# A change to a kernel

A Trainium2 kernel in Tile. Each change is traced through the code before it is run; then its result is given, and at the end why.

## The inputs

From the reference program:

~~~python
D_MODEL = 1024
BATCH = 1
SEQ = 256
DEPTH = 2
GRID_W = 64
CTX_LEN = 256
N_MIXERS = 2
CHUNK = 128
D_FF = 2816
FFN_RES = 0.5
NORM_EPS = 1e-6
N_MOD = 9
M_HEADS = 8
M_DK = D_MODEL // 16
M_DV = D_MODEL // M_HEADS
M_QK = M_HEADS * M_DK
M_V = M_HEADS * M_DV
CONV_W = 5
M_IN = 2 * M_QK + 2 * M_V + 4 * M_HEADS
M_INIT = -1e30
R_HEADS = 4
R_DK = D_MODEL // R_HEADS
R_DV = 2 * R_DK
R_QK = R_HEADS * R_DK
R_V = R_HEADS * R_DV
R_IN = 2 * R_QK + 2 * R_V
ROPE_BASE = 10000.0
N_A = (DEPTH + 1) // 2
N_B = DEPTH // 2
kernel_name = "hybrid_mlstm_retention_macaron_dit"
F32 = jnp.float32
_drawn_inputs = setup_inputs
def setup_inputs(seed: int = 0) -> dict:
    key = jax.random.key(seed)
    ks = jax.random.split(key, 20)
    nrm = lambda k, shape, s: jax.random.normal(k, shape, F32) * s
    x = nrm(ks[0], (BATCH, SEQ, D_MODEL), 1.0)
    c = nrm(ks[1], (BATCH, D_MODEL), 1.0)
    ctx = nrm(ks[2], (BATCH, CTX_LEN, D_MODEL), 1.0)
    c_ctx = nrm(ks[3], (D_MODEL,), 1.0)
    mod_w = nrm(ks[4], (DEPTH, D_MODEL, N_MOD * D_MODEL), 0.5 * D_MODEL ** -0.5)
    mod_b = nrm(ks[5], (DEPTH, N_MOD * D_MODEL), 0.01)
    norm_g = 1.0 + nrm(ks[6], (DEPTH, 3, D_MODEL), 0.01)
    ffn_w13 = nrm(ks[7], (DEPTH, 2, D_MODEL, 2 * D_FF), D_MODEL ** -0.5)
    ffn_w2 = nrm(ks[8], (DEPTH, 2, D_FF, D_MODEL), D_FF ** -0.5)
    m_w_in = nrm(ks[9], (N_A, D_MODEL, M_IN), D_MODEL ** -0.5)
    f_bias = jnp.linspace(3.0, 6.0, M_HEADS, dtype=F32)
    zero_h = jnp.zeros((M_HEADS,), F32)
    m_gate_b = jnp.concatenate([zero_h, f_bias, zero_h, f_bias]) + nrm(ks[10], (N_A, 4 * M_HEADS), 0.1)
    m_conv_w = nrm(ks[11], (N_A, CONV_W, 2 * M_QK), CONV_W ** -0.5)
    m_norm_g = 1.0 + nrm(ks[12], (N_A, M_V), 0.01)
    m_w_out = nrm(ks[13], (N_A, M_V, D_MODEL), M_V ** -0.5)
    r_w_in = nrm(ks[14], (N_B, D_MODEL, R_IN), D_MODEL ** -0.5)
    decay0 = jnp.log(jnp.exp2(5.0 + jnp.arange(R_HEADS, dtype=F32)) - 1.0)
    r_decay = decay0 + nrm(ks[15], (N_B, 2, R_HEADS), 0.05)
    r_norm_g = 1.0 + nrm(ks[16], (N_B, R_V), 0.01)
    r_w_out = nrm(ks[17], (N_B, R_V, D_MODEL), R_V ** -0.5)
    final_g = 1.0 + nrm(ks[18], (D_MODEL,), 0.01)
    return {"x": x, "c": c, "ctx": ctx, "c_ctx": c_ctx, "mod_w": mod_w, "mod_b": mod_b,
            "norm_g": norm_g, "ffn_w13": ffn_w13, "ffn_w2": ffn_w2, "m_w_in": m_w_in,
            "m_gate_b": m_gate_b, "m_conv_w": m_conv_w, "m_norm_g": m_norm_g, "m_w_out": m_w_out,
            "r_w_in": r_w_in, "r_decay": r_decay, "r_norm_g": r_norm_g, "r_w_out": r_w_out,
            "final_g": final_g}
def setup_inputs(seed=0):
    import zlib
    import numpy as np
    out = dict(_drawn_inputs(seed))
    spreads = {}
    factors = {'mod_b': 3.616, 'norm_g': 8.0, 'm_norm_g': 8.0, 'r_norm_g': 8.0, 'final_g': 5.807}
    for name, (base, spread) in spreads.items():
        noise = np.random.default_rng([zlib.crc32(name.encode()), seed]).standard_normal(out[name].shape)
        drawn = base * np.exp(spread * noise) if base else spread * noise
        out[name] = __import__('jax').numpy.asarray(drawn.astype(out[name].dtype))
    for name, factor in factors.items():
        out[name] = (out[name] * factor).astype(out[name].dtype)
    return out
~~~

## The kernel

This version passes the check below. Parts that the changes do not touch are left out, as marked.

~~~python
from contextlib import ExitStack
import numpy as np
import concourse.bacc as bacc
import concourse.bass as bass
import concourse.tile as tile
from concourse import mybir
from concourse.bass_utils import run_bass_kernel_spmd
F32 = mybir.dt.float32
F32R = mybir.dt.float32r
AF = mybir.ActivationFunctionType
ALU = mybir.AluOpType
AX = mybir.AxisListType
PSUM = bass.MemoryType.PSUM
DM = 1024
KT = 8
DFF = 2816
NT = 512
EPS = 1e-6
NEG = -1e30
def shape_consts():
    i = np.arange(128)
    s, t = i[:, None], i[None, :]
    ident = np.eye(128)
    up = (s <= t) * 1.0
    low = (s >= t) * 1.0
    c1 = np.concatenate([ident, up, low], 1).astype(np.float32)
# ... lines 27 to 38 left out
    A = {k: np.asarray(v) for k, v in inputs.items()}
# ... lines 40 to 71 left out
def build(nc, tc, dr, out):
    V, S, G, TE = nc.vector, nc.scalar, nc.gpsimd, nc.tensor
    es = ExitStack()
    def pool(name, bufs=1, st=es, **k):
        return st.enter_context(tc.tile_pool(name=name, bufs=bufs, **k))
    const = pool("const")
    raws = pool("raws", 3)
    wsp = pool("wsp", 4)
# ... lines 80 to 83 left out
    psA = pool("psA", 4, space=PSUM)
    psY = pool("psY", 4, space=PSUM)
    def bankA():
        return psA.tile([128, 512], F32, name="A", tag="A")
    def bankY():
        return psY.tile([128, 512], F32, name="Y", tag="Y")
    def t2k(dtype=F32, n=512):
        return tmp.tile([128, 520], dtype, name="t", tag="t")[:, :n]
    def in_order():
        return tc.manual_schedule(engines={mybir.EngineType.PE})
    def seg(s):
        return slice(s * 256, s * 256 + 256)
    V.memset(fill.tile([128, 24], F32, name="fill"), 0.0)
    V.memset(const.tile([128, 8], F32, name="fill0"), 0.0)
    ident = const.tile([128, 128], F32, name="ident")
    nc.gpsimd.dma_start(out=ident, in_=dr["c1"][:, 0:128])
    ones = const.tile([128, 128], F32, name="ones")
    V.memset(ones, 1.0)
    mhalf = const.tile([128, 16], F32, name="mhalf")
    V.memset(mhalf, -0.5)
    VT = const.tile([128, 72], F32, name="VT")
    sv = ExitStack()
    VB = pool("vb", 1, sv, side="right").tile([128, 192], F32, name="VB")
    XT = const.tile([128, KT, NT], F32, name="XT")
    xh = const.tile([128, KT, NT], F32R, name="xh")
    xl = const.tile([128, KT, NT], F32R, name="xl")
# ... lines 110 to 114 left out
    FG = VT[:, 64:72]
# ... lines 116 to 118 left out
    def split2(src, hi, lo):
        S.activation(out=hi, in_=src, func=AF.Copy)
        def low():
            return V.tensor_tensor(out=lo, in0=src, in1=hi.bitcast(F32), op=ALU.subtract)
        return U["low"].append(low) if "low" in U else low()
    def mm3(ps, l, r, first, last):
        TE.matmul(ps, l[0], r[0], start=first, stop=False)
        TE.matmul(ps, l[0], r[1], start=False, stop=False)
        return TE.matmul(ps, l[1], r[0], start=False, stop=last)
    def rstd_of(ms, n, scale):
# ... lines 129 to 135 stand in the diff
        keep = k in (0, 6, 7)
        sq = nrm.tile([128, 256], F32, name="nacc" if keep else "nsq", bufs=4 if keep else 2)
        S.activation(out=sq, in_=src, func=AF.Square)
        if keep:
            N.setdefault(s, []).append(sq)
        else:
            G.tensor_tensor(out=N[s][0], in0=N[s][0], in1=sq, op=ALU.add)
    def norm_rstd(N, s, ps):
        for t in range(2):
            for i, a in enumerate(N[s]):
                TE.matmul(ps[:, 256 + t:257 + t], a[:, t * 128:(t + 1) * 128], ones[:, 0:1],
                          start=(i == 0), stop=(i == len(N[s]) - 1))
        return rstd_of(ps[:, 256:258], 2, 1.0 / DM)
    def norm_bcast(r, ps):
        for t in range(2):
            TE.matmul(ps[:, t * 128:(t + 1) * 128], r[:, t:t + 1].to_broadcast([128, 128]), ident,
                      start=True, stop=True)
        return ps[:, 0:256]
    def norm_apply(s, l, j, bc, ks=range(KT)):
        for k in ks:
            x, h, lo = XT[:, k, seg(s)], xh[:, k, seg(s)], xl[:, k, seg(s)]
            t = t2k(n=256)
            g_, b_ = GP[l][:, s, j, k:k + 1], MD[l][:, s, 24 * j + k:24 * j + k + 1]
            if k % 2:
                V.tensor_tensor(out=t, in0=x, in1=bc, op=ALU.mult)
                u = t2k(n=256)
                S.activation(out=u, in_=t, func=AF.Identity, scale=g_, bias=b_)
                split2(u, h, lo)
            else:
                V.scalar_tensor_tensor(out=t, in0=x, scalar=g_, in1=bc, op0=ALU.mult, op1=ALU.mult)
                S.activation(out=h, in_=t, func=AF.Identity, bias=b_)
                V.scalar_tensor_tensor(out=lo, in0=t, scalar=b_, in1=h.bitcast(F32), op0=ALU.add, op1=ALU.subtract)
    def norm_seg(N, s, l, j, steps=False):
        ps = bankA() if s == 0 else bankY()
        r = []
        def sums():
            r.append(norm_rstd(N, s, ps))
        def rest():
            norm_apply(s, l, j, norm_bcast(r[0], ps))
        if steps:
# ... lines 176 to 181 stand in the diff
    def mods_finish(l, ns, ws):
        for n in ns[::2]:
            j, e = n // 6, n // 2 % 3
            for w in ws:
                m = MD[l][:, w, n * 4:n * 4 + 8]
                if e == 1:
                    V.scalar_tensor_tensor(out=GP[l][:, w, j], in0=m, scalar=1.0,
                                           in1=NG[:, (l * 3 + j) * 8:(l * 3 + j) * 8 + 8], op0=ALU.add, op1=ALU.mult)
                if e == 2:
                    V.tensor_scalar(out=GT[l][:, w, j], in0=m, scalar1=(1.0 if j == 1 else 0.5), scalar2=None,
                                    op0=ALU.mult)
    def mod_pieces(groups, mp):
        pieces = [(l, g, f) for l, g in groups for f in range(g[0] * 4, g[-1] * 4 + 4)]
        raw = {}
        def need(l, f):
            return (1,) if l == 1 and f >= 40 else (0, 1)
        def load(i):
            l, g, f = pieces[i]
            raw[i] = mp["r"].tile([128, DM], F32, name="mr", tag="mr")
            nc.sync.dma_start(out=raw[i], in_=dr["mod_t"][l, f * 128:(f + 1) * 128, :])
        def add(i):
# ... lines 203 to 206 left out
            for w in need(l, f):
                V.tensor_tensor_reduce(out=mp["j"], in0=raw[i], in1=mp["c"][:, w], scale=1.0,
# ... lines 209 to 213 left out
        def piece(i):
            def fn(W):
                with tc.issue_after(state["lo"].ins):
# ... lines 217 to 219 left out
    def spread(res, extra, marks):
        mixed, done = [], 0
        for i, r in enumerate(res):
            mixed.append(r)
# ... lines 224 to 230 left out
    def ffn(l, which, segs, groups, on_tile, on_seg, first="seg"):
# ... lines 232 to 236 left out
        P = {}
        res = []
# ... lines 239 to 241 left out
        def start(W):
            if groups:
                mp["r"] = pool("mr", 3, st)
                if first == "k":
                    mp["c"], mp["j"] = U["mc"], U["mj"]
                else:
                    mp["c"] = mc = pool("mc", 1, st).tile([128, 2, DM], F32, name="mc")
                    mp["j"] = pool("mj", 1, st).tile([128, DM], mybir.dt.bfloat16, name="mj")
                    nc.gpsimd.dma_start(out=mc.rearrange("p w k -> p (w k)"), in_=dr["cc"].to_broadcast([128, 2 * DM]))
                    for w in range(2):
                        S.activation(out=mc[:, w], in_=mc[:, w], func=AF.Silu)
            P["g"] = pool("g", 12, st)
            P["s"] = pool("s", 4, st)
        if first != "k":
            res.append((start, None, None))
        parts = ((0, 10), (10, 12))
        for d0, nd in parts:
            for p in range(d0, d0 + nd, 2):
                sv = {}
                for ab in range(2):
                    col = ab * DFF + p * 128
                    src = w13[:, col:col + 256].rearrange("(k p) c -> p k c", p=128)
                    def half(W, hf, p=p, ab=ab, sv=sv, cols=None, mid=True):
                        if hf == 0 and ("ps", ab) not in sv:
                            sv["ps", ab] = {m: bankY() if first == "k" and p == 2 and ab == 0 else bankA() for m in range(2)}
                        ps = sv["ps", ab]
# ... lines 268 to 271 left out
                        for k, m in order:
                            mm3(ps[m][:, b:e], [W(i, k)[:, m * 128:(m + 1) * 128] for i in range(2)],
                                (xh[:, k, b:e], xl[:, k, b:e]), k == 0, k == KT - 1)
                        if hf == 0 and mid:
                            W.mid()
                    def done(p=p, ab=ab, sv=sv):
                        ps = sv["ps", ab]
                        for m in range(2):
                            if ab == 0:
                                sv[m] = P["s"].tile([128, 512], F32, name="s", tag="s")
                                S.activation(out=sv[m][:, a:z], in_=ps[m][:, a:z], func=AF.Silu)
                            else:
                                g = P["s"].tile([128, 512], F32, name="s", tag="s")
                                V.tensor_tensor(out=g[:, a:z], in0=sv[m][:, a:z], in1=ps[m][:, a:z], op=ALU.mult)
# ... lines 286 to 292 left out
                        done()
                    def fn_seg(W, ab=ab, half=half, done=done, sv=sv):
                        sv["W", ab], sv["half", ab], sv["done", ab] = W, half, done
                        for hf in range(2):
                            half(W, hf, cols=(0, 256), mid=ab == 0)
                        if ab:
                            for x in range(2):
                                for hf in range(2):
                                    sv["half", x](sv["W", x], hf, cols=(256, 512), mid=False)
                                if x == 0:
                                    W.mid()
# ... lines 304 to 311 stand in the diff
                            res += [(start, None, None)] + late
                    else:
                        by_seg = p == 0 and first == "seg" and len(segs) > 1
                        res.append((fn_seg, src, "k2n" if ab else "kn") if by_seg else
                                   (fn, src, "kn" if p == 0 and first == "seg" else "k" + narrow))
            ku = [(k, min(4, d0 + nd - k)) for k in range(d0, d0 + nd, 4)]
            fin = d0 == parts[-1][0]
            for mg in range(2):
                Y = {}
                for k0, nk in ku:
# ... lines 322 to 325 left out
                    last = k0 == ku[-1][0]
                    stop = last or (pair and k0 == ku[-3][0])
# ... lines 328 to 342 left out
                    def fn(W, k0=k0, nk=nk, mg=mg, Y=Y, f=f, last=last, fin=fin, stop=stop):
                        if f:
                            Y.update({m: bankY() for m in range(4)})
                        def done(m):
                            for s in segs:
                                accum(mg * 4 + m, Y[m][:, seg(s)], GT[l][:, :, j], s)
                                if fin and last:
                                    on_tile(s, mg * 4 + m)
                        products(W, Y, a, z, k0, nk, f, stop, done, W)
                        if last and fin and mg == 1:
                            on_seg(segs[0])
                    def fn0(W, k0=k0, nk=nk, Y=Y):
                        Y.update({m: bankA() for m in range(4)})
                        Y["W"] = W, k0, nk
                        products(W, Y, 0, 256, k0, nk, True, False, None, W)
                    def fn1(W, k0=k0, nk=nk, Y=Y):
# ... lines 359 to 366 left out
                        Y.update({m: bankY() for m in range(4)})
                        with tc.issue_after(i.ins), in_order():
# ... lines 369 to 372 left out
                    if pair and k0 >= ku[-2][0]:
                        res.append((fn1, src, "k2n") if last else (fn0, src, "kn"))
                    else:
                        res.append((fn, src, "k" + narrow))
        n = len(res)
        if groups:
            ex = mod_pieces(groups, mp)
            own = len(groups[0][1]) * 4 if (l, 6 * j + 4) == (groups[0][0], groups[0][1][0]) else 0
            res = spread(res, ex, [(2, 0)] + [(11, own)] * (own > 0) + [(n - 5, len(ex))])
        res.append((lambda W: st.close(), None, None))
        if first == "k":
            res.append((lambda W: sm.close(), None, None))
        return res
    def logsig(dst, src, n):
        sp = t2k()
        z, w, q, m = [sp[:, i * n:(i + 1) * n] for i in range(4)]
        S.activation(out=z, in_=src, func=AF.Abs)
        S.activation(out=z, in_=z, func=AF.Exp, scale=-1.0)
        V.tensor_scalar(out=w, in0=z, scalar1=2.0, scalar2=None, op0=ALU.add)
        V.reciprocal(out=w, in_=w)
        V.tensor_tensor(out=w, in0=w, in1=z, op=ALU.mult)
        V.tensor_tensor(out=q, in0=w, in1=w, op=ALU.mult)
        V.tensor_scalar(out=z, in0=q, scalar1=1.0 / 15, scalar2=1.0 / 13, op0=ALU.mult, op1=ALU.add)
# ... lines 396 to 398 left out
        V.tensor_tensor(out=z, in0=z, in1=w, op=ALU.mult)
        V.tensor_scalar(out=m, in0=src, scalar1=0.0, scalar2=None, op0=ALU.min)
        V.scalar_tensor_tensor(out=dst, in0=z, scalar=-2.0, in1=m, op0=ALU.mult, op1=ALU.add)
# ... lines 402 to 410 left out
    def mlstm(on_tile, on_seg):
        win = dr["m_in"]
        st = ExitStack()
        res = []
        X = {}
        def start(W):
# ... lines 417 to 422 left out
            wg = t2k(n=256).rearrange("p (k c) -> p k c", k=KT)
            nc.gpsimd.dma_start(out=wg, in_=win[:, 3072:3104].rearrange("(k p) c -> p k c", p=128))
            qk = [p.tile([128, 2, 2, NT], F32, name=f"qk{h}", tag=f"qk{h}") for h in range(2)]
            X["q"], X["k"] = [z[:, 0] for z in qk], [z[:, 1] for z in qk]
# ... lines 427 to 431 left out
            wgh = X["p2"].tile([128, KT, 128], F32R, name="b4", tag="b4")
            wgl = X["p2"].tile([128, KT, 128], F32R, name="b4", tag="b4")
            G.memset(wgh.bitcast(F32), 0.0)
            G.memset(wgl.bitcast(F32), 0.0)
            split2(wg, wgh[:, :, 0:32], wgl[:, :, 0:32])
            X["wg"] = (wgh, wgl)
        res.append((start, None, None))
        def qk(u):
            src = win[:, u * 256:(u + 1) * 256].rearrange("(k p) c -> p k c", p=128)
            def products(W, pp, b, e, mid):
                for hf in range(2):
                    ks = range(hf * 4, hf * 4 + 4)
                    for k, m in ([(k, m) for k in ks for m in range(2)] if e - b == 256 else
                                 [(k, m) for m in range(2) for k in ks]):
                        mm3(pp[m][:, b:e], [W(i, k)[:, m * 128:(m + 1) * 128] for i in range(2)],
                            (xh[:, k, b:e], xl[:, k, b:e]), k == 0, k == KT - 1)
                    if hf == 0 and mid:
                        W.mid()
            def fn(W):
                pp = {m: bankA() for m in range(2)}
                if u == 0:
                    X["first"] = W, pp
                    products(W, pp, 0, 256, True)
                elif u == 2:
# ... lines 456 to 463 stand in the diff
                    products(W, pp, 0, 512, True)
                    conv(u, pp)
            def conv(u, pp):
                for m in range(2):
                    c = u * 2 + m
                    pad = t2k(n=520).rearrange("p (s t) -> p s t", s=2)
                    G.memset(pad[:, :, 0:2], 0.0)
                    G.memset(pad[:, :, 258:260], 0.0)
                    S.activation(out=pad[:, :, 2:258], in_=pp[m].rearrange("p (s t) -> p s t", s=2), func=AF.Copy)
                    cv = t2k()
                    cs = cv.rearrange("p (s t) -> p s t", s=2)
                    V.tensor_scalar(out=cs, in0=pad[:, :, 0:256], scalar1=CW[:, c:c + 1], scalar2=None, op0=ALU.mult)
                    for w in range(1, 5):
                        V.scalar_tensor_tensor(out=cs, in0=pad[:, :, w:w + 256], scalar=CW[:, w * 8 + c:w * 8 + c + 1],
                                               in1=cs, op0=ALU.mult, op1=ALU.add)
                    S.activation(out=X["q" if c < 4 else "k"][c % 4 // 2][:, c % 2, :], in_=cv, func=AF.Silu)
            return (fn, src, "kn" if u == 0 else "k2n" if u == 2 else "k")
        def vo(u):
            Y = {}
            r = []
            for kh in range(2):
                src = win[kh * 512:(kh + 1) * 512, 1024 + u * 512:1024 + (u + 1) * 512].rearrange(
                    "(k p) c -> p k c", p=128)
                def fn(W, kh=kh):
                    if kh == 0:
                        for t in range(4):
                            Y[t] = bankY()
                        if u < 2:
                            if u:
                                X["v"][u] = X["p"].tile([128, 4, 4, 129], F32, name=f"v{u}")
                            G.memset(X["v"][u][:, :, :, 128:129], 1.0)
                        else:
                            X["so"][u - 2] = X["p"].tile([128, 4, 512], F32, name=f"so{u}")
                            ng = X["p"].tile([128, 512], F32, name="ng", tag="ng")
                            nc.gpsimd.dma_start(
                                out=ng, in_=dr["m_ng"][:, (u - 2) * 512:(u - 1) * 512].to_broadcast([128, 512]))
                            G.tensor_scalar(out=ng, in0=ng, scalar1=0.5, scalar2=None, op0=ALU.mult)
                            X["ng"] = ng
                    token_major(W, Y, range(4), kh)
                    for t in range(4):
                        if kh == 1:
                            if u < 2:
                                S.activation(out=X["v"][u][:, t, :, 0:128],
                                             in_=Y[t].rearrange("p (h e) -> p h e", h=4), func=AF.Copy)
                            else:
                                so = X["so"][u - 2][:, t, :]
                                S.activation(out=so, in_=Y[t], func=AF.Tanh, scale=0.5)
                                V.scalar_tensor_tensor(out=so, in0=so, scalar=1.0, in1=X["ng"],
                                                       op0=ALU.add, op1=ALU.mult)
                r.append((fn, src, "k"))
            return r
        def wout(hh, u):
# ... lines 516 to 539 left out
            def fn(W):
                products(W, {m: bankY() for m in range(4)}, u, 0, 512, done((0, 1)), W)
            def fn0(W):
                X["W"] = W
                products(W, {m: bankA() for m in range(4)}, 0, 0, 256, done((0,)), W)
            def fn1(W):
                W0 = X["W"]
                i = products(W, {m: bankA() for m in range(4)}, 1, 0, 256, done((0,)))
                norm = on_seg(0, True)
                with tc.issue_after(i.ins), in_order():
                    products(W0, {m: bankY() for m in range(4)}, 0, 256, 512, done((1,)), among=norm)
                    W.mid()
                    products(W, {m: bankY() for m in range(4)}, 1, 256, 512, done((1,)))
                on_seg(1)
# ... lines 554 to 560 stand in the diff
        res += v3[:1] + [part(intra, 0, 1)] + v3[1:] + [wout(0, 0), part(intra, 1, 1), wout(0, 1)]
        res += [part(fin, 0, 1), part(fin, 1, 1), wout(1, 0), wout(1, 1)]
        res.append((lambda W: st.close(), None, None))
        return res
    def gates(X):
        p = X["p"]
        ps = bankY()
        wgh, wgl = X["wg"]
        for k in range(KT):
            mm3(ps, (wgh[:, k, :], wgl[:, k, :]), (xh[:, k, :], xl[:, k, :]), k == 0, k == KT - 1)
        gr = t2k()
        S.activation(out=gr[:32], in_=ps[:32], func=AF.Identity, bias=X["gb"])
        gb = bankA()
        ps = gb[:, 0:128]
        for t in range(4):
            TE.transpose(ps[:, t * 32:(t + 1) * 32], gr[:32, t * 128:(t + 1) * 128], ident[:32, :32])
        pv = ps.rearrange("p (s c d g) -> p d s g c", s=2, c=2, d=2)
        gt = t2k(n=128)
# ... lines 579 to 585 left out
        ps = gb[:, 128:256]
        TE.matmul(ps[:, 0:32], X["up"], lf[:, 0:32], start=True, stop=True)
        TE.matmul(ps[:, 32:64], X["low"], lf[:, 32:64], start=True, stop=True)
        TE.matmul(ps[0:1, 64:128], ones[:, 0:1], lf, start=True, stop=True)
        b = p.tile([128, 64], F32, name="b")
        V.tensor_copy(out=b, in_=ps[:, 0:64])
        bl = p.tile([1, 64], F32, name="bl")
        V.tensor_copy(out=bl, in_=ps[0:1, 64:128])
        a = p.tile([128, 64], F32, name="a")
        V.tensor_tensor(out=a, in0=ig, in1=b, op=ALU.subtract)
        ps = gb[:, 256:448]
        TE.transpose(ps[:64, 0:128], a, ident)
        cmt = t2k()
        cm = [cmt[:64, 0:256], cmt[:64, 256:512]]
        G.memset(cmt[:64], -3e38)
        V.tensor_copy(out=cm[0][:, 64:192], in_=ps[:64, 0:128])
        al = p.tile([64, 1], F32, name="al")
        V.reduce_max(out=al, in_=cm[0][:, 64:192], axis=AX.X)
        TE.matmul(ps[0:1, 128:192], al, ident[:64, :64], start=True, stop=True)
        alr = p.tile([1, 64], F32, name="alr")
        V.tensor_copy(out=alr, in_=ps[0:1, 128:192])
# ... lines 607 to 625 left out
        ps = gb[:, 0:129]
        TE.matmul(ps[:, 0:128], ones[0:1, :], rows.rearrange("p a r -> p (a r)"), start=True, stop=True)
        TE.matmul(ps[:64, 128:129], rows[:, 0, :], ones[0:1, 0:1], start=True, stop=True)
        mm = p.tile([128, 128], F32, name="mm")
        V.tensor_copy(out=mm, in_=ps[:, 0:128])
        mpc = p.tile([64, 1], F32, name="mpc")
        V.tensor_copy(out=mpc, in_=ps[:64, 128:129])
        nw = t2k(n=256)[:64].rearrange("p (a t) -> p a t", a=2)
        nm = nw[:, 0]
        V.tensor_scalar(out=nm, in0=cmax, scalar1=mpc, scalar2=-1.0, op0=ALU.max, op1=ALU.mult)
        S.activation(out=nw[:, 1], in_=nm, func=AF.Exp, bias=mpc)
# ... lines 637 to 640 left out
        V.tensor_tensor(out=ws, in0=a, in1=mm[:, 64:128], op=ALU.subtract)
        S.activation(out=ws, in_=ws, func=AF.Exp)
        wp = p.tile([128, 64], F32, name="wp")
        V.tensor_tensor(out=wp, in0=mm[:, 0:64], in1=mm[:, 64:128], op=ALU.subtract)
        S.activation(out=wp, in_=wp, func=AF.Exp)
        ps = gb[:, 256:320]
        TE.transpose(ps[:, 0:64], nm, ident[:64, :64])
        em = p.tile([128, 64], F32, name="em")
        V.tensor_tensor(out=em, in0=ps[:, 0:64], in1=b, op=ALU.subtract)
        S.activation(out=em, in_=em, func=AF.Exp)
        X.update(a=a, nwd=nwd, ws=ws, wp=wp, em=em)
    def ktok(X, hh):
        kt = X["p"].tile([128, 4, 256], F32, name="kt", tag="kt")
        for tt in range(2):
            ps = bankA()
            for t in range(2):
                for m in range(2):
                    TE.transpose(ps[:, (t * 2 + m) * 128:(t * 2 + m + 1) * 128],
                                 X["k"][hh][:, m, (tt * 2 + t) * 128:(tt * 2 + t + 1) * 128], ident)
            S.activation(out=kt[:, tt * 2:tt * 2 + 2, :].rearrange("p t c -> p (t c)"), in_=ps, func=AF.Copy)
        X["kt"] = kt
    def states(X, hh):
        kt, v = X["kt"], X["v"][hh]
        for n in range(3):
            for d in range(2):
# ... lines 666 to 668 left out
                kw = t2k(n=256)
# ... lines 670 to 674 left out
                ps = bankA()[:, :258].rearrange("p (i e) -> p i e", i=2)
                for h in range(4):
                    o = (h % 2) * 64
                    TE.matmul(ps[o:o + 64, h // 2, :], kw[:, h * 64:(h + 1) * 64], v[:, t, h, :], start=True, stop=True)
# ... lines 679 to 688 left out
    def intra(X, s, hh):
        q, k, v = X["q"][hh], X["k"][hh], X["v"][hh]
        ti = [slice(s * 256 + c * 128, s * 256 + c * 128 + 128) for c in range(2)]
        sb = [bankA() for _ in range(2)]
        with in_order():
            for i in range(2):
                for c in range(2):
                    for g in range(2):
                        x, o = (i * 2 + c) * 128, g * 64
                        TE.matmul(sb[g][:, x:x + 128], k[o:o + 64, i, ti[c]], q[o:o + 64, i, ti[c]],
# ... lines 699 to 702 left out
        for d in range(2):
# ... lines 704 to 706 left out
            WI = t2k().rearrange("p (i t) -> p i t", i=2)
# ... lines 708 to 712 left out
            G.affine_select(out=E, in_=E, pattern=[[0, 8], [sg, 128]], base=0, channel_multiplier=-sg,
                            compare_op=ALU.is_ge, fill=NEG)
            for x in range(8):
                S.activation(out=E[:, x], in_=E[:, x], func=AF.Exp, bias=X["a"][:, r0 + x:r0 + x + 1])
# ... lines 717 to 722 left out
            for c in range(2):
                n = s * 2 + (c ^ d)
                hv = hs[:, c].rearrange("p (i g) e -> p g i e", g=2)
                pb = [bankA()[:, :258].rearrange("p (i e) -> p i e", i=2) for _ in range(2)]
                with in_order():
                    for g in range(2):
                        for i in range(2):
                            TE.matmul(pb[g][:, i, :], E[:, i * 4 + g * 2 + c], v[:, s * 2 + c, 2 * i + g, :],
                                      start=(i == 0 or n == 0), stop=(n == 0))
                    for i in range(2 * (n > 0)):
                        for g in range(2):
                            o = g * 64
                            TE.matmul(pb[g][:, i, :], WI[o:o + 64, i, c * 128:c * 128 + 128], X["C", d, n - 1][o:o + 64, i],
                                      start=False, stop=(i == 1))
                for g in range(2):
                    dn = small.tile([128, 2], F32, name="dn")
                    S.activation(out=dn, in_=pb[g][:, :, 128], func=AF.Abs)
# ... lines 740 to 742 left out
                    for i in range(2):
                        if d == 0:
                            S.activation(out=hg[:, i, :], in_=pb[g][:, i, 0:128], func=AF.Copy, scale=dn[:, i:i + 1])
# ... lines 746 to 748 left out
    def fin(X, s, hh):
# ... lines 750 to 759 left out
        r = rstd_of(mv[:, :, 1], 8, 1.0)
        nb = small.tile([128, 8], F32, name="nb")
        V.scalar_tensor_tensor(out=nb, in0=mv[:, :, 0], scalar=-1.0, in1=r, op0=ALU.mult, op1=ALU.mult)
        for h in range(8):
# ... lines 764 to 766 left out
            else:
                S.activation(out=hx[:, h, :], in_=hx[:, h, :], func=AF.Identity, scale=r[:, h:h + 1],
                             bias=nb[:, h:h + 1])
        for c in range(2):
            t = s * 2 + c
            hf = hs[:, c].rearrange("p h e -> p (h e)")
            G.tensor_tensor(out=hf, in0=hf, in1=X["so"][hh][:, t, :], op=ALU.mult)
            ps = bankA()
            for h in range(4):
                TE.transpose(ps[:, h * 128:(h + 1) * 128], hs[:, c, h, :], ident)
# ... lines 777 to 779 left out
    def retention(on_tile, on_seg):
        win = dr["r_in"]
        st = ExitStack()
        res = []
        X = {}
# ... lines 785 to 802 left out
        def rope(hl, pe, po):
# ... lines 804 to 808 left out
            G.tensor_tensor(out=dst[:, 0, :], in0=t[0], in1=t[1], op=ALU.subtract)
            t = [t2k(n=256) for _ in range(2)]
            V.tensor_tensor(out=t[0], in0=pe, in1=X["sin"], op=ALU.mult)
            V.tensor_tensor(out=t[1], in0=po, in1=X["cos"], op=ALU.mult)
            G.tensor_tensor(out=dst[:, 1, :], in0=t[0], in1=t[1], op=ALU.add)
            split2(dst, *hl)
        def proj_k(h):
            X[h] = H = {}
            def fn(W):
                H["k"] = pair("k", [128, 2, NT])
                pp = [bankA() for _ in range(2)]
                for b, z in ([(0, 256), (256, 512)] if h == 0 else [(0, 512)]):
                    for hf in range(2):
                        ks = range(hf * 4, hf * 4 + 4)
                        for k, e in ([(k, e) for k in ks for e in range(2)] if h == 0 else
                                     [(k, e) for e in range(2) for k in ks]):
                            mm3(pp[e][:, b:z], [W(i, k)[:, e, :] for i in range(2)],
                                (xh[:, k, b:z], xl[:, k, b:z]), k == 0, k == KT - 1)
# ... lines 827 to 833 left out
        def proj_q(h):
            H = X[h]
            def fn(W):
                H["q"] = [z[:, 16:528].rearrange("p (e t) -> p e t", e=2) for z in pair("q", [128, 576])]
                pp = [bankA() for _ in range(2)]
                for hf in range(2):
                    for e in range(2):
                        for k in range(hf * 4, hf * 4 + 4):
                            mm3(pp[e][:, 0:256], [W(i, k)[:, e, :] for i in range(2)],
                                (xh[:, k, 256:512], xl[:, k, 256:512]), k == 0, k == KT - 1)
# ... lines 844 to 847 left out
        def proj_vg(h, vg):
# ... lines 849 to 852 left out
            for kh in range(2):
                src = win[kh * 512:(kh + 1) * 512, c0 + h * 512:c0 + (h + 1) * 512].rearrange("(k p) c -> p k c", p=128)
                def fn(W, kh=kh):
                    if kh == 0:
# ... lines 857 to 860 left out
                            H["ng"] = X["p2"].tile([128, 512], F32, name="ng", tag="ng")
                            nc.gpsimd.dma_start(
                                out=H["ng"], in_=dr["r_ng"][:, h * 512:(h + 1) * 512].to_broadcast([128, 512]))
                        for t in tt:
                            Y[t] = bankY()
                    token_major(W, Y, tt, kh)
                    for t in tt:
                        if kh == 1:
                            if vg == 0:
                                split2(Y[t], *(z[:, t, :] for z in H["v"]))
                            else:
                                g = H["g"][:, t - 2, :]
                                S.activation(out=g, in_=Y[t], func=AF.Silu)
                                G.tensor_tensor(out=g, in0=g, in1=H["ng"], op=ALU.mult)
                r.append((fn, src, "k"))
            return r
        def decay(h):
            def fn(W):
                D = X["p"].tile([128, 4, 256], F32, name="D", tag="D")
                lg0, lg1 = X["lg"][:, h:h + 1], X["lg"][:, 4 + h:5 + h]
                for i in range(2):
                    t = t2k(n=256)
                    kw0 = dict(bias=X["nl"][:, h:h + 1]) if i else {}
                    kw1 = dict(bias=X["nl"][:, 4 + h:5 + h]) if i else {}
                    S.activation(out=D[:, i, :], in_=X["a0"], func=AF.Exp, scale=lg0, **kw0)
                    S.activation(out=t, in_=X["b0"], func=AF.Exp, scale=lg1, **kw1)
                    G.tensor_tensor(out=D[:, i, :], in0=D[:, i, :], in1=t, op=ALU.add)
                dx = D[:, 2:4, :].rearrange("p a t -> p (a t)")
                t = t2k()
                S.activation(out=dx, in_=X["pos"], func=AF.Exp, scale=lg0)
                S.activation(out=t, in_=X["neg"], func=AF.Exp, scale=lg1)
                G.tensor_tensor(out=dx, in0=dx, in1=t, op=ALU.mult)
                for i in range(2):
                    z = D[:, 2 + i, i * 128:(i + 1) * 128]
                    G.tensor_tensor(out=z, in0=z, in1=ident, op=ALU.add)
                X[h]["D"] = D
            return (fn, None, None)
        def scores(h):
            def fn(W):
# ... lines 900 to 902 left out
                for b in range(2):
                    ps = bankA()
                    with in_order():
# ... lines 906 to 910 left out
                    t = t2k()
# ... lines 912 to 916 left out
        def values(h):
            def fn(W):
                H = X[h]
                H["y"] = {}
                for t in range(2):
                    ps = bankY()
# ... lines 923 to 929 left out
                    r = rstd_of(mv[:, 1:2], 1, 1.0)
# ... lines 931 to 935 left out
        def turn(h):
            def fn(W):
# ... lines 938 to 940 left out
                for t in range(2):
                    ps = bankA()
                    for m in range(4):
                        X["last"] = TE.transpose(ps[:, m * 128:(m + 1) * 128], H["y"][t][:, m * 128:(m + 1) * 128], ident)
# ... lines 945 to 948 left out
        def outp(h):
            r = []
            for u in range(2):
                src = dr["r_out"][h * 512:(h + 1) * 512, u * 512:(u + 1) * 512].rearrange("(k p) c -> p k c", p=128)
                def fn(W, u=u):
                    yh, yl = X[h]["yT"]
                    ps = {m: bankA()[:, :256] for m in range(4)}
# ... lines 956 to 968 left out
                r.append((fn, src, "kn"))
            return r
        def behind(step):
            def fn(W):
                with tc.issue_after(X["last"].ins):
                    step[0](W)
            return (fn,) + step[1:]
        for h in range(4):
            res += [proj_k(h), decay(h), proj_q(h)]
            if h:
                res.append(turn(h - 1))
            v = proj_vg(h, 0)
            g = proj_vg(h, 1)
            res += [v[0], scores(h), v[1]]
            if h:
                o = outp(h - 1)
                res += (g + [values(h), o[0], turn(3), behind(o[1])]) if h == 3 else (o + g + [values(h)])
            else:
                res += g + [values(h)]
        res += outp(3)
        res.append((lambda W: st.close(), None, None))
        return res
    N0, N1, N2, N3, N4, N5, N6 = ({} for _ in range(7))
    s0, sm = ExitStack(), ExitStack()
    U = {}
    def mod_load(k):
        U["w", k] = w = U["pw"].tile([128, KT, 256], F32, name="w", tag="w")
        nc.sync.dma_start(out=w.rearrange("p c f -> p (c f)"), in_=dr["mod_s"][k])
    def first_load(n, h):
        src = steps[wsteps[n]][1]
        if h == 0:
            raw[n] = raws.tile([128, 2048], F32, name="raw", tag="raw")
        nc.sync.dma_start(out=raw[n][:, h * 1024:(h + 1) * 1024].rearrange("p (a b) -> p a b", a=4),
                          in_=src[:, h * 4:h * 4 + 4])
    def mod_sums(k):
        U["m", k] = ps = bankY()
        for c in range(KT):
            g = c % 4 * 32
            TE.matmul(ps[g:g + 32, 0:256], U["sc"][:, c], U["w", k][:, c], start=(c < 4), stop=(c >= 4))
        U["s", k] = sm_ = U["ps2"].tile([128, 256], F32, name="sm", tag="sm")
        S.activation(out=sm_, in_=ps[:, 0:256], func=AF.Copy)
    def mod_turn(k):
        ps = U["m", k]
        for e in range(2):
            TE.matmul(ps[:, 256 + 2 * e:258 + 2 * e], U["s", k][:, e * 128:(e + 1) * 128], CMB, start=True, stop=True)
        V.tensor_scalar(out=MD[0][:, :, k], in0=ps[:, 256:258], scalar1=MB[:, k:k + 1], scalar2=None, op0=ALU.add)
        V.tensor_scalar(out=GP[0][:, :, 0, k], in0=ps[:, 258:260], scalar1=U["mb1"][:, k:k + 1], scalar2=NG[:, k:k + 1],
                        op0=ALU.add, op1=ALU.mult)
    def normed(k, bc, between=None):
        t = t2k()
        for s in range(2):
            V.scalar_tensor_tensor(out=t[:, seg(s)], in0=XT[:, k, seg(s)], scalar=GP[0][:, s, 0, k:k + 1], in1=bc[:, seg(s)],
                                   op0=ALU.mult, op1=ALU.mult)
            U["hi", k] = S.activation(out=xh[:, k, seg(s)], in_=t[:, seg(s)], func=AF.Identity, bias=MD[0][:, s, k:k + 1])
        if between:
            between()
        for s in range(2):
            U["lo", k] = V.scalar_tensor_tensor(out=xl[:, k, seg(s)], in0=t[:, seg(s)], scalar=MD[0][:, s, k:k + 1],
# ... lines 1027 to 1032 stand in the diff
                          start=(k == 0 and i == 0 and x is xh), stop=(k == KT - 1 and x is xl))
    def first_stage():
        U["p"] = p = pool("st0", 1, s0)
        U["pw"] = pool("st1", 6, s0)
        U["ps2"] = pool("st2", 2, s0)
        pc = pool("sc", 1, sm, side="right")
        U["mc"] = mc = pc.tile([128, 2, DM], F32, name="mc")
        U["mj"] = pc.tile([128, DM], mybir.dt.bfloat16, name="mj")
        for k in range(0, KT, 2):
            nc.sync.dma_start(out=XT[:, k:k + 2, :], in_=dr["xt"][:, k:k + 2, :])
        nc.sync.dma_start(out=VT, in_=dr["vec"])
# ... lines 1044 to 1046 left out
        first_load(1, 0)
        for k in (1, 2, 3, 4):
            mod_load(k)
        first_load(0, 1)
        first_load(1, 1)
        for k in (5, 6, 7):
            mod_load(k)
        nc.sync.dma_start(out=mc.rearrange("p w k -> p (w k)"), in_=dr["cc"].to_broadcast([128, 2 * DM]))
        warm = p.tile([128, NT], F32R, name="warm")
        V.memset(warm.bitcast(F32), 1.0)
        U["sc"] = sc = p.tile([128, KT, 32], F32, name="scz")
# ... lines 1058 to 1066 stand in the diff
            S.activation(out=sq, in_=XT[:, k, :], func=AF.Square)
            if k:
                V.tensor_tensor(out=acc, in0=acc, in1=sq, op=ALU.add)
        S.activation(out=sc[:, :, 0:2], in_=VT[:, 0:16].rearrange("p (w k) -> p k w", w=2), func=AF.Silu)
        U["mb1"] = mb1 = p.tile([128, 8], F32, name="mb1")
        V.tensor_scalar(out=mb1, in0=MB[:, 8:16], scalar1=1.0, scalar2=None, op0=ALU.add)
        ps = bankY()
        for t in range(4):
            TE.matmul(ps[:, t:t + 1], acc[:, t * 128:(t + 1) * 128], ones[:, 0:1], start=True, stop=True)
        r = rstd_of(ps[:, 0:4], 4, 1.0 / DM)
        mod_sums(0)
        ps = bankY()
# ... lines 1079 to 1084 stand in the diff
        normed(0, ps, lambda: [f() for f in low])
        bc = p.tile([128, NT], F32, name="bc")
        S.activation(out=bc, in_=ps, func=AF.Copy)
        first_k(0, 0)
        split(1, 0)
        mod_sums(1)
        first_k(1, 0)
        mod_turn(1)
        normed(1, bc)
        mod_sums(2)
        mod_turn(2)
        for k in range(1, KT):
            if k + 1 < KT:
                normed(k + 1, bc)
            first_k(0, k)
            if k + 2 < KT:
                mod_sums(k + 2)
            if k == 2:
                split(0, 1)
                split(1, 1)
            first_k(1, k)
            if k + 2 < KT:
                mod_turn(k + 2)
# ... lines 1108 to 1139 stand in the diff
    f00 = ffn(0, 0, both, [(0, range(4, 6)), (0, range(6, 10)), (0, range(10, 16))], *into(N1, 0, 1), first="k")
    steps = f00[:2] + [(lambda W: s0.close(), None, None)]
    steps += f00[2:]
    steps += mlstm(*into(N2, 0, 2))
# ... lines 1144 to 1151 stand in the diff
    AHEAD = 3
    def load(n):
        _, src, mode = steps[wsteps[n]]
        a, b = src.shape[1], src.shape[2]
        r = raws.tile([128, 2048], F32, name="raw", tag="raw")
        nc.sync.dma_start(out=r[:, :a * b].rearrange("p (a b) -> p a b", a=a), in_=src)
        raw[n] = r
    def split(n, half):
        _, src, mode = steps[wsteps[n]]
        a, b = src.shape[1], src.shape[2]
# ... lines 1162 to 1165 left out
        hi = wsp.tile([128, 1088], F32R, name="wh", tag="wh")[:, o:o + na * b]
        lo = wsp.tile([128, 1088], F32R, name="wl", tag="wl")[:, o:o + na * b]
        src_ = raw[n][:, half * 1024:half * 1024 + na * b]
        if mode[:2] == "eo":
# ... lines 1170 to 1172 left out
            state["lo"] = split2(src_, hv, lv)
            halves[n, half] = (hv, lv)
        else:
            state["lo"] = split2(src_, hi, lo)
            halves[n, half] = tuple(z.rearrange("p (a b) -> p a b", a=na) for z in (hi, lo))
    todo = []
    for n in range(len(wsteps)):
        if steps[wsteps[n]][2] != "raw":
            todo += [(n, 0), (n, 1)]
    state = {"loaded": 0, "split": 0}
    def split_to(h):
        while state["split"] < len(todo) and 2 * todo[state["split"]][0] + todo[state["split"]][1] < h:
            if todo[state["split"]][0] >= state["loaded"]:
                break
            split(*todo[state["split"]])
            state["split"] += 1
# ... lines 1189 to 1195 left out
    for i, (fn, src, mode) in enumerate(steps):
# ... lines 1197 to 1200 left out
        if mode == "own":
            state["loaded"] = n + 1
            fn(Unit(n, src))
            continue
        while state["loaded"] < len(wsteps) and state["loaded"] < n + (AHEAD + 1 if n > 1 else 1):
            load(state["loaded"])
            state["loaded"] += 1
        with ExitStack() as late:
            if n == 2:
                for z in ("hi", "lo"):
                    late.enter_context(tc.issue_after(U[z, 7].ins))
# ... lines 1212 to 1214 left out
~~~

## The check

Each version is built for the chip and then run in the instruction-level simulator with its race detector on. The run must end, and the outputs must be finite and agree with the reference within bounds. A version can fail by a data race, a semaphore race, a deadlock, NaN or inf, wrong values, a read of memory that it has not written, or a refusal by the build. The simulator fills memory that was never written with NaN and refuses most reads of bytes that still belong to an earlier tile. Tile gives a tile its slot at its first write; tiles of one tag take their slots in the order in which the code first writes them, while other ready work may be reordered; a deadlock over slots is found when the kernel is built.

## Change 1, to the kernel above

~~~diff
--- before.py
+++ after.py
@@ -129,7 +129,7 @@
         a = small.tile([128, 16], F32, name="rsa")[:, :n]
         V.tensor_scalar(out=a, in0=ms, scalar1=scale, scalar2=EPS, op0=ALU.mult, op1=ALU.add)
         b = small.tile([128, 16], F32, name="rsb")[:, :n]
-        G.tensor_tensor(out=b, in0=a, in1=mhalf[:, :n], op=ALU.pow)
+        state["pow"] = G.tensor_tensor(out=b, in0=a, in1=mhalf[:, :n], op=ALU.pow)
         return b
     def norm_tile(N, s, k):
         src = XT[:, k, seg(s)]
@@ -176,6 +176,17 @@
             return {4: sums, 9: rest}
         sums()
         rest()
+    def norm_alone(N, s, l, j):
+        ps, spare = bankY(), bankY()
+        def keep_busy(n):
+            for _ in range(n):
+                TE.matmul(spare[:, :128], ident, ident, start=True, stop=True)
+        with in_order():
+            r = norm_rstd(N, s, ps)
+            keep_busy(4)
+            bc = norm_bcast(r, ps)
+            keep_busy(5)
+        norm_apply(s, l, j, bc)
     def accum(k, ps, gate, s):
         V.scalar_tensor_tensor(out=XT[:, k, seg(s)], in0=ps, scalar=gate[:, s, k:k + 1], in1=XT[:, k, seg(s)],
                                op0=ALU.mult, op1=ALU.add)
@@ -304,8 +315,7 @@
                                 sv["done", x]()
                     if first == "k" and p == 0:
                         def fn0(W, ab=ab, sv=sv):
-                            sv["ps", ab] = U["ps", ab] = {m: bankA() for m in range(2)}
-                            first_products[ab](W)
+                            first_products[ab](W, sv)
                         res.append((fn0, src, "own"))
                         late.append((lambda W, done=done: done(), None, None))
                         if ab:
@@ -456,8 +466,9 @@
                     W0, pp0 = X["first"]
                     products(W, pp, 0, 256, False)
                     products(W0, pp0, 256, 512, False)
+                    conv(0, pp0)
+                    gates(X)
                     W.mid()
-                    conv(0, pp0)
                     products(W, pp, 256, 512, False)
                     conv(2, pp)
                 else:
@@ -554,7 +565,7 @@
             return ((fn, src, "k") if hh == 0 else (fn0, src, "kn") if u == 0 else (fn1, src, "k2n"))
         def part(f, *a):
             return (lambda W: f(X, *a), None, None)
-        res += [qk(0), qk(2), part(gates)] + vo(0) + [qk(1), qk(3)]
+        res += [qk(0), qk(2)] + vo(0) + [qk(1), qk(3)]
         v1, v2, v3 = vo(1), vo(2), vo(3)
         res += [part(ktok, 0), part(states, 0), part(intra, 0, 0)] + v1 + [part(intra, 1, 0)]
         res += v2[:1] + [part(ktok, 1)] + v2[1:] + [part(states, 1), part(fin, 0, 0), part(fin, 1, 0)]
@@ -1027,6 +1038,8 @@
                                                 in1=xh[:, k, seg(s)].bitcast(F32), op0=ALU.add, op1=ALU.subtract)
     def first_k(ab, k):
         W = U["W", ab]
+        if k == 0:
+            U["sv", ab]["ps", ab] = U["ps", ab] = {m: bankA() for m in range(2)}
         for i, x in ((0, xh), (1, xh), (0, xl)):
             for m in range(2):
                 TE.matmul(U["ps", ab][m], W(i, k)[:, m * 128:(m + 1) * 128], x[:, k, :],
@@ -1058,9 +1071,11 @@
         V.memset(sc, 0.0)
         G.tensor_tensor(out=small.tile([128, 16], F32, name="rsb")[:, :4], in0=ones[:, :4], in1=mhalf[:, :4], op=ALU.pow)
         S.activation(out=small.tile([128, 16], F32, name="rsa")[:, :1], in_=ones[:, :1], func=AF.Silu)
-        idle = bankY()
-        for _ in range(34):
-            TE.matmul(idle, warm[:, :128], warm, start=True, stop=True)
+        idle = bankA()
+        def keep_busy(n):
+            for _ in range(n):
+                TE.matmul(idle, warm[:, :128], warm, start=True, stop=True)
+        keep_busy(29)
         acc = p.tile([128, NT], F32, name="acc")
         for k in range(KT):
             sq = t2k() if k else acc
@@ -1079,6 +1094,7 @@
         for t in range(4):
             TE.matmul(ps[:, t * 128:(t + 1) * 128], r[:, t:t + 1].to_broadcast([128, 128]), ident, start=True, stop=True)
         mod_turn(0)
+        keep_busy(7)
         U["low"] = low = []
         split(0, 0)
         del U["low"]
@@ -1108,32 +1124,50 @@
         for w in range(2):
             S.activation(out=mc[:, w], in_=mc[:, w], func=AF.Silu)
         state["split"] = 4
-    def first_a(W):
-        U["W", 0] = W
-    def first_b(W):
-        U["W", 1] = W
+    def first_a(W, sv):
+        U["W", 0], U["sv", 0] = W, sv
+    def first_b(W, sv):
+        U["W", 1], U["sv", 1] = W, sv
         E = mybir.EngineType
         with tc.manual_schedule(engines={E.PE, E.Activation, E.DVE, E.Pool, E.SP}):
             first_stage()
     first_products = (first_a, first_b)
-    def tail_tile(s, k):
-        norm_tile(N6, s, k)
-        y = t2k(n=256)
-        V.tensor_scalar(out=y, in0=XT[:, k, 256:512], scalar1=FG[:, k:k + 1], scalar2=None, op0=ALU.mult)
+    def tail_room(W):
+        U["fd"] = pool("fd", 1).tile([128, KT, 128], F32, name="fd")
+    def tail_diag(W):
+        with tc.issue_after(state["pow"].ins):
+            for k in range(KT):
+                G.tensor_scalar(out=U["fd"][:, k, :], in0=ident, scalar1=FG[:, k:k + 1], scalar2=None, op0=ALU.mult)
+    def tail_turn(k):
         for t in range(2):
             if k % 4 == 0:
                 U["o", t, k // 4] = bankA()
-            TE.transpose(U["o", t, k // 4][:, (k % 4) * 128:(k % 4 + 1) * 128], y[:, t * 128:(t + 1) * 128], ident)
+            TE.matmul(U["o", t, k // 4][:, (k % 4) * 128:(k % 4 + 1) * 128], XT[:, k, 256 + t * 128:384 + t * 128],
+                      U["fd"][:, k, :], start=True, stop=True)
+    def tail_tile(s, k):
+        norm_tile(N6, s, k)
+        if k < KT - 2:
+            tail_turn(k)
     def tail_seg(s):
-        r = norm_rstd(N6, 1, bankY())
+        ms = [bankY()[:, 0:1] for _ in range(2)]
+        with in_order():
+            tail_turn(KT - 2)
+            for i, a in ((1, 1), (0, 0), (2, 2)):
+                for t in range(2):
+                    TE.matmul(ms[t], N6[1][a][:, t * 128:(t + 1) * 128], ones[:, 0:1], start=(i == 1), stop=(i == 2))
+            tail_turn(KT - 1)
+        r = []
+        for t in range(2):
+            r.append(rstd_of(ms[t], 1, 1.0 / DM))
         for t in range(2):
             o = tmp.tile([128, 520], F32, name="t", tag="t")[:, :512], tmp.tile([128, 520], F32, name="t", tag="t")[:, :512]
             for h in range(2):
                 if h:
-                    V.tensor_scalar(out=o[h], in0=U["o", t, h], scalar1=r[:, t:t + 1], scalar2=None, op0=ALU.mult)
+                    V.tensor_scalar(out=o[h], in0=U["o", t, h], scalar1=r[t], scalar2=None, op0=ALU.mult)
                 else:
-                    S.activation(out=o[h], in_=U["o", t, h], func=AF.Copy, scale=r[:, t:t + 1])
-                nc.sync.dma_start(out=out[t * 128:(t + 1) * 128, h * 512:(h + 1) * 512], in_=o[h])
+                    S.activation(out=o[h], in_=U["o", t, h], func=AF.Copy, scale=r[t])
+                (nc.sync if h else nc.scalar).dma_start(
+                    out=out[t * 128:(t + 1) * 128, h * 512:(h + 1) * 512], in_=o[h])
     def into(N, l, j):
         return (lambda s, k: norm_tile(N, s, k)), (lambda s, steps=False: norm_seg(N, s, l, j, steps))
     both = (0, 1)
@@ -1144,8 +1178,10 @@
     steps += ffn(0, 1, both, [(0, range(16, 18)), (1, range(0, 4)), (1, range(6, 10))], *into(N3, 1, 0))
     steps += ffn(1, 0, both, [(1, range(4, 6)), (1, range(10, 18))], *into(N4, 1, 1))
     steps.append((lambda W: sv.close(), None, None))
-    steps += retention(*into(N5, 1, 2))
-    steps += ffn(1, 1, (1,), [], tail_tile, tail_seg)
+    steps += retention(into(N5, 1, 2)[0], lambda s: norm_alone(N5, s, 1, 2))
+    steps += [(tail_room, None, None)]
+    last = ffn(1, 1, (1,), [], tail_tile, tail_seg)
+    steps += last[:4] + [(tail_diag, None, None)] + last[4:]
     wsteps = [i for i, s_ in enumerate(steps) if s_[1] is not None]
     wi = {i: n for n, i in enumerate(wsteps)}
     raw, halves = {}, {}
~~~

### Trace

1. The hunks in order.
 - `rstd_of`: stores the Pool instruction as `state["pow"]`.
 - `norm_alone`: new; two Y banks, PE order fixed, 9 filler matmuls.
 - ffn `fn0`: the allocation of the two A banks leaves it; `sv` is passed on.
 - mlstm `qk(2)`: `conv(0, pp0)` and `gates(X)` now precede `W.mid()`; the separate gates step goes.
 - `first_k`: allocates the A banks at k == 0.
 - `first_stage`: `idle` moves from Y to A, 29 fillers and then 7 more.
 - Tail: `fd` [128, 8, 128] F32, diagonal matmuls in place of transposes, two Y banks `ms`, two `rstd_of` calls, half the stores on `nc.scalar`.
 - Step list: `norm_alone` for retention, `tail_room`, `tail_diag`.

2. `state["pow"]`. Is `state` bound when `rstd_of` first runs? It is assigned before the loop over `steps`, and `first_stage` runs only inside that loop through `fn0`. `tail_diag` reads it long after the first pow. Its `.ins` is used as `state["lo"].ins` is, and both it and the diagonal writes are on Pool. Closed by `state = {"loaded": 0, "split": 0}`.

3. First-stage names. `first_a(W, sv)` stores the dict of p = 0; `first_b` stores the same dict as `U["sv", 1]` and then calls `first_stage`. `first_k(0, 0)` sets `sv["ps", 0]` and `first_k(1, 0)` sets `sv["ps", 1]`, before any matmul reads `U["ps", ab]`. At k = 1 and k = 7 the branch is skipped and the same banks accumulate. The readers are the `late` `done()` steps, appended behind both own steps. Every name is bound before its read.

4. A banks in the first stage: five tiles on four slots. First writes: `idle`, `ps0[0]`, `ps0[1]`, `ps1[0]`, `ps1[1]`. Does the fifth wait for ever? The last access of `idle` is `keep_busy(7)`, printed before `first_k(0, 0)`, so its release waits only on earlier PE instructions. The Trainium skill's PSUM page has matmuls start and complete in program order. The fifth tile takes the slot of `idle`, and `start=(k == 0 and i == 0 and x is xh)` clears the bits there. No cycle.

5. Y banks in the first stage, without `idle`. Order: the sums tile, m0, the broadcast `ps`, m1, then m2 on the sums slot (read by `rstd_of`), m3 on the m0 slot (read by `mod_turn(0)`), m4 on the slot of `ps` (read by `normed(0, ps, ...)` and by the `bc` copy, both earlier). With k = 2 and later, each `mod_turn` precedes the reuse. The manual order over all engines holds no use before its release. `warm` is memset before and lives in `p` until `s0.close()`, two steps on.

6. Gates inside `qk(2)`. A slots: `pp0` two, `pp` two, and `gb` is the fifth. `pp0[0]` is read by `conv(0, pp0)`, now printed before `gates(X)`, so `gb` gets its slot without waiting for `pp`, which stays open. Had gates come before that conv, a cycle would be possible; it does not. Afterwards `products(W, pp, 256, 512, False)` writes columns 256:512 of `pp` with `start` at k == 0; columns 0:256 are complete, so clearing the bank's bits costs nothing.

7. Data for gates. `mm3(ps, ..., (xh[:, k, :], xl[:, k, :]), ...)` reads both segments; segment 1 of xh was already consumed by `products(W0, pp0, 256, 512, False)` just above, so its writers are in front. `X["wg"]` comes from mlstm's `start`; the other X entries come from lines left out, but the old gates step also followed this function directly and `gates` uses no conv output. Rotating `t` tiles: conv's pads and outputs are consumed within conv, gates' own ones within gates. W.mid still follows the last read of W0, so a split into a wsp slot waits only on earlier code.

8. `norm_alone`. `N5[1]` holds three tiles (k = 0, 6, 7). Sums go to `ps[:, 256]` and `ps[:, 257]`, each group closed before the next; `rstd_of` reads; 4 fillers go to `spare`; the broadcast writes `ps[:, 0:256]` behind r; 5 fillers. Could PE in fixed order wait on something behind itself? r needs DVE and Pool, which need only the two sums. `spare` needs a Y slot, whose earlier owners have their readers in earlier code. The clear by the broadcast's `start=True` hits finished sums only. `ident` is written by DMA; `spare` is never read. The lambda takes one argument; retention's call of `on_seg` is in lines left out, so its form is not visible.

9. `fd` space and order. 8 * 128 * 4 = 4096 bytes per partition, opened after retention's `st.close()` and before the last ffn's pools, so the stack nests. That ffn has empty `groups`, so no `mr` (3 * 4096), `mc` (8192) or `mj` (2048) is opened, unlike earlier ffns; `VB` is closed too. Growth fits under their peak on the printed lines.

10. `fd` bytes. All eight slices are written in `tail_diag`, after `last[:4]`; the first read is `tail_turn(0)` in the down-projection's last unit. The Pool operands `ident`, `fd` and `FG[:, k:k + 1]` are all SBUF; no PSUM is touched. Fresh memory is covered by `for k in range(KT)`.

11. `tail_turn` arithmetic. lhsT is `XT[:, k, 256 + t*128 : 384 + t*128]`: t = 0 gives 256:384, t = 1 gives 384:512. The product with a diagonal FG gives out[token, d] = XT[d, token] * FG[d], the old transposed value. k = 0 and k = 4 allot two A banks each, four in total, and that unit's products use Y. Columns within a bank are disjoint and each group is one matmul, so `start=True` destroys nothing. k = 6 and 7 run in `tail_seg`, which is called after all `done(m)`.

12. Tail sums. a order 1, 0, 2: start at a = 1, add a = 0, stop at a = 2. Indices 0, 1, 2 are the accumulated k = 0..5, k = 6 and k = 7, so all eight are counted. The t groups interleave, but `ms[0]` and `ms[1]` are separate banks, so neither clears the other's bits. Their slots come from Y[0..3], whose `accum` reads are already printed. PE order waits for k = 7 only at a = 2 and `tail_turn(KT - 1)`, whose inputs need no later PE work.

13. Two live `rsb` tiles. `r` keeps both before the first use, so tag `rsb` needs two slots. With one slot the second pow would wait on a reader printed later, a deadlock at build. The `bufs` of `small` stands in a line left out; the printed code nowhere holds two `rsb` at once. This stays open, though a single buffer for a pool of small scratch tiles rewritten in loops (`dn`, `nb`) would be unlikely.

14. Stores. o[0] leaves by `nc.scalar`, o[1] by `nc.sync`; DRAM ranges by t and h are disjoint, and both queues take plain copies. `scalar1=r[t]` is [128, 1], as before.

15. Weighing: no certain fault was met. The open points are the slots of `small` and the unseen retention call. The riskiest new access is `gb` in the A pool while `pp` is open, closed by `conv(0, pp0)` printed ahead of `gates(X)`. The forecast is a pass.

Verdict before the run: it passes the check (chance of passing: 83 in 100).

### Result

The version passed the check.

## Why change 1 passed

A near version deadlocked:

~~~text
DeadlockException: Deadlock detected!
Tile ng_4617 (needed by I-4618, InstDMACopy from kernel.py::509) is waiting for a slot of tag 'ng' (without tag= or offset=, a tile's tag is its name) of pool 'mx' (bufs=1); all of that tag's slots are held by ng_4308.
Tile A_3301 (needed by I-3302, InstMatmult from kernel.py::587) is waiting for a slot of tag 'A' (without tag= or offset=, a tile's tag is its name) of pool 'psA' (bufs=4); all of that tag's slots are held by A_3120, A_3121, A_3176, A_3177.
[cut]
~~~

From that version to this one:

~~~diff
--- before.py
+++ after.py
@@ -467,7 +467,7 @@
                     products(W, pp, 0, 256, False)
                     products(W0, pp0, 256, 512, False)
+                    conv(0, pp0)
                     gates(X)
                     W.mid()
-                    conv(0, pp0)
                     products(W, pp, 256, 512, False)
                     conv(2, pp)
~~~

The tightest place is the A pool inside `qk(2)`. It has four slots (`psA = pool("psA", 4, space=PSUM)`). When `gates(X)` runs, `pp0` holds two and `pp` holds two, because `pp` is still to be filled by `products(W, pp, 256, 512, False)`. `gates` takes a fifth tile, `gb = bankA()`. `conv(0, pp0)` reads both banks of `pp0` and is their last use, so printed before `gates(X)` it lets a slot come free for `gb`.

In the near version that line stood behind `gates(X)` and `W.mid()`. The message says a matmul's tile `A_3301` waits while four A tiles, `A_3120`, `A_3121`, `A_3176` and `A_3177`, hold every slot. The message gives no variable names, but with the diff's line shifts `kernel.py::587` is the first `TE.transpose` of `gates`, which writes `gb`; so `gb` waits, and the four holders are the two tiles of `pp0` and the two of `pp`. `pp` could not be released before its later products, and the conv of `pp0` stood behind the gate work. Ready work may be reordered, but this conv could not run ahead: its `pad` is a `t` tile, tiles of one tag are first written in printed order, and the `t` tile `nw` of `gates`, printed before it, is first written from `mpc`, which is copied out of `gb`. The rule comes from the message and the code: when all slots of its tag are held, a tile waits until one of the holders is released. The `ng_4617` line names a DMA copy into a tile of the tag `ng` in pool `mx`; the shown difference between the versions does not touch it, so it is likely a consequence of the same block.

On a chip. No chip run of this version is shown, and a pass in the simulator leaves that open.

The trace in hindsight. The forecast was right. Step 6 decided it: five A tiles on four slots, with `conv(0, pp0)` printed ahead of `gates(X)`; it also named the cycle of the reverse order, though only as "a cycle would be possible", where the near version did deadlock.

No step that decides the forecast is false, but three hold a false remark. Step 5 puts `s0.close()` two steps on; it is the step right after the one that runs `first_stage`. Step 10 puts `tail_turn(0)` in the down-projection's last unit; `on_tile(s, mg * 4 + m)` calls it in the last unit of `mg` = 0, with the units of `mg` = 1 still to come, and `fd` is written before either. Step 13 calls one `rsb` slot a deadlock; the readers of `r[0]` do not need the second pow and may be scheduled ahead of it, so the printed order alone makes no cycle. Recounted: `fd` is 8 * 128 * 4 = 4096 bytes; the tail takes four A banks; the first stage's five A tiles are on four slots.

Step 13 rested on a left-out line, the `bufs` of `small`, and on a guess; the pass settles that the build found no deadlock over `rsb`. Step 8 left retention's call of `on_seg` open; the pass settles that it fits the one-argument lambda. Steps 7 and 9 partly rest on left-out lines too.

To carry over. When a step that takes a PSUM tile is moved between two halves of a product whose banks stay open, count the tag's slots at that point, and check that the last reader of one of the held tiles is printed before the new tile's first write.
